# A change to a kernel

A Trainium2 kernel in Tile. Each change is traced through the code before it is run; then its result is given, and at the end why.

## The inputs

From the reference program:

~~~python
D_MODEL = 1024
BATCH = 1
SEQ = 256
DEPTH = 2
D_FF = 2816
CONV_K = 4
SSM_EXPAND = 2
SSM_INNER = SSM_EXPAND * D_MODEL
SSM_HEAD_DIM = 64
SSM_HEADS = SSM_INNER // SSM_HEAD_DIM
SSM_GROUPS = 4
SSM_STATE = 128
SSM_CONV_DIM = SSM_INNER + 2 * SSM_GROUPS * SSM_STATE
SSM_CHUNK = 128
DN_HEADS = 8
DN_HEAD_K = 128
DN_HEAD_V = 128
DN_K_DIM = DN_HEADS * DN_HEAD_K
DN_V_DIM = DN_HEADS * DN_HEAD_V
DN_CONV_DIM = 2 * DN_K_DIM + DN_V_DIM
DN_CHUNK = 64
IN_SPLIT_SIZES = (SSM_INNER, SSM_CONV_DIM, SSM_HEADS,
                  DN_CONV_DIM, DN_V_DIM, DN_HEADS, DN_HEADS,
                  D_MODEL, D_MODEL)
IN_DIM = sum(IN_SPLIT_SIZES)
EPS = 1e-6
HEAD_DIM = 64
N_HEADS_MOBA = 6
N_HEADS_MLA = 4
N_HEADS_FOX = 6
MOBA_BLOCK = 256
MOBA_TOPK = 3
MOBA_Q_BLOCK = 32
Q_BLOCK = 128
MLA_Q_RANK = 256
MLA_KV_RANK = 128
MLA_NOPE_DIM = 64
MLA_ROPE_DIM = 32
MLA_V_DIM = 64
MLA_QK_DIM = MLA_NOPE_DIM + MLA_ROPE_DIM
ROPE_THETA = 10000.0
T5_BUCKETS = 32
T5_MAX_DIST = 1024
def setup_inputs(seed=0):
    out = dict(first_inputs(seed))
    for name, value in second_inputs(seed + 1).items():
        if name != "x":
            out[name + "_2"] = value
    return out
def setup_inputs(seed=0):
    import zlib
    import numpy as np
    out = dict(_drawn_inputs(seed))
    spreads = {}
    factors = {'dn_norm': 4.252, 'ffn2_norm': 3.655, 'conv_b_2': 4.938, 'ssm_norm': 3.075}
    for name, (base, spread) in spreads.items():
        noise = np.random.default_rng([zlib.crc32(name.encode()), seed]).standard_normal(out[name].shape)
        drawn = base * np.exp(spread * noise) if base else spread * noise
        out[name] = __import__('jax').numpy.asarray(drawn.astype(out[name].dtype))
    for name, factor in factors.items():
        out[name] = (out[name] * factor).astype(out[name].dtype)
    return out
~~~

## The kernel

This version passes the check below. Parts that the changes do not touch are left out, as marked.

~~~python
import math
from contextlib import ExitStack
import numpy as np
import concourse.bass as bass
from concourse import mybir
F32 = mybir.dt.float32
F32R = mybir.dt.float32r
I32 = mybir.dt.int32
AF = mybir.ActivationFunctionType
OP = mybir.AluOpType
AX = mybir.AxisListType
PSUM = bass.MemoryType.PSUM
DRAM = bass.MemoryType.DRAM
D = 1024
S = 256
KD = D // 128
LAYERS = 2
FF = 2816
FJ = FF // 128
EPS = 1e-6
NEG = -1e30
RAW = 3
HL = 5
RSQ = (1597263007.0, 0.3123514932567423, -1.5610239475568417, 3.1839079101845655,
       -3.434151023002557, 2.498915580260239)
C_ZS, C_XBC, C_DT, C_QKV, C_ZD = 0, 2048, 5120, 5152, 8224
C_B, C_A, C_GS, C_GD = 9248, 9256, 9264, 10288
P_AQ, P_AK, P_AV, P_CQ, P_FQ, P_FK, P_FV = 0, 384, 768, 1152, 1568, 1952, 2336
LEVELS = (1, 2, 4, 8, 16, 32, 64)
def stream_plan():
    out = []
    def cm(name, l, cols):
        def f(a):
            w = a[name][l].reshape(KD, 128, -1)
            return np.stack([w[:, :, c:c + 128] for c in cols], 2).transpose(1, 0, 2, 3)
        return f, len(cols) * D // 2, len(cols) * D // 2
    def tm(name, l, c0, n, k0):
        def f(a):
            return a[name][l].reshape(KD, 128, -1)[k0:k0 + 4, :, c0:c0 + n].transpose(1, 0, 2)
        return f, 2 * n, 2 * n
    def rows(name, l, j):
        def f(a):
            w = a[name][l]
            return w.reshape(-1, 128, D)[2 * j:2 * j + 2].transpose(1, 0, 2)
        return f, D, D
    def small(l):
        def f(a):
            w = a["w_in"][l].reshape(KD, 128, -1)
            return np.concatenate([w[:, :, C_DT:C_DT + 32], w[:, :, C_B:C_B + 16]], 2).transpose(1, 0, 2)
        return f, KD * 24, KD * 24
    def lat(l):
        def f(a):
            uq = a["w_uq_2"][l].reshape(2, 128, 384).transpose(1, 0, 2).reshape(128, -1)
            return np.concatenate([uq, a["w_ukv_2"][l]], 1)
        return f, 768, 512
    def add(key, fn):
        out.append((key, fn[1:], fn[0]))
    def ffn(tag, l, w_in, w_out):
        for j in range(FJ):
            add((tag + "i", l, j), cm(w_in, l, [j * 128, FF + j * 128]))
        for j in range(FJ // 2):
            add((tag + "o", l, j), rows(w_out, l, j))
    for l in range(LAYERS):
        ffn("f1", l, "ffn1_w_in", "ffn1_w_out")
        def zd(q):
            for i in range(2):
                add(("zd", l, q, i), tm("w_in", l, C_ZD + q * 512, 512, 4 * i))
        def qkv(q):
            for h in range(4 * q, 4 * q + 4):
                add(("qk", l, h), cm("w_in", l, [C_QKV + h * 128, C_QKV + 1024 + h * 128]))
            for i in range(2):
                v = C_QKV + 2048 + (4 * q + 2 * i) * 128
                add(("v", l, q, i), cm("w_in", l, [v, v + 128]))
# ... lines 74 to 114 left out
def param_plan():
    out = []
    def vec(name, l):
        def f(a):
            return a[name][l].reshape(-1, 128).T
        return f
    def conv(name, l):
        def f(a):
            w = a[name][l]
            return w.reshape(w.shape[0], -1, 128).transpose(2, 1, 0)
        return f
    for l in range(LAYERS):
        for n in ("ffn1_norm", "mix_norm", "ffn2_norm"):
            out.append((n, l, KD, vec(n, l)))
        out.append(("ssm_conv_w", l, 96, conv("ssm_conv_w", l)))
        out.append(("ssm_conv_b", l, 24, vec("ssm_conv_b", l)))
        out.append(("dn_conv_w", l, 96, conv("dn_conv_w", l)))
        out.append(("ssm_norm", l, 16, vec("ssm_norm", l)))
        out.append(("dn_norm", l, 1, vec("dn_norm", l)))
    for l in range(LAYERS):
        for n in ("ln_mix_pre_2", "ln_ffn_pre_2"):
            out.append((n, l, KD, vec(n, l)))
        out.append(("conv_w_2", l, 132, conv("conv_w_2", l)))
        out.append(("conv_b_2", l, 44, vec("conv_b_2", l)))
        out.append(("q_norm_2", l, 2, vec("q_norm_2", l)))
        out.append(("kv_norm_2", l, 1, vec("kv_norm_2", l)))
    return out
ROWS = [(n, l, w) for l in range(LAYERS) for n, w in
        (("ssm_dt_bias", 32), ("dn_dt_bias", 8), ("ssm_a_log", 32), ("dn_a_log", 8), ("ssm_d", 32), ("b_f_2", 6))]
def constants():
    i = np.arange(128)
    f = np.float32
    c1 = [("ident", np.eye(128)), ("triu", i[:, None] <= i[None, :]), ("sl", i[:, None] > i[None, :]),
          ("ones", np.ones((128, 1)))]
    for b in LEVELS:
        bi = i // b
        c1.append((f"m{b}", (bi[None, :] % 2 == 1) & (bi[:, None] == bi[None, :] - 1)))
    c1.append(("m1t", c1[4][1].T))
    q = i[:, None]
    k2 = np.arange(256)[None, :]
    mask = np.concatenate([np.where(i[None, :] <= q, 0, NEG), np.where(k2 <= q + 128, 0, NEG)], 1)
    inv = (f(10000.0) ** (-np.arange(16, dtype=f) / f(16))).astype(f)
    ang = np.arange(S, dtype=f)[:, None] * inv[None, :]
    cs = np.stack([np.cos(ang), np.sin(ang)], 1).reshape(2, 128, 32).transpose(1, 0, 2).reshape(128, 64)
    c2 = [("mask", mask), ("cs", cs)]
    offs, o = {}, 0
    for n, a in c1 + c2:
        offs[n] = (o, a.shape[1])
        o += a.shape[1]
    n1 = sum(a.shape[1] for _, a in c1)
    arr = np.concatenate([np.asarray(a, f) for _, a in c1 + c2], 1)
    rel = 255 - np.arange(511)
    n = np.maximum(rel, 0)
    large = 16 + (np.log(np.maximum(n, 1).astype(f) / f(16)) / f(math.log(1024 / 16)) * f(16)).astype(np.int32)
    bucket = np.where(n < 16, n, np.minimum(large, 31))
    oh = np.zeros((33, 511), f)
    ok = rel >= 0
    oh[bucket[ok], np.nonzero(ok)[0]] = 1.0
    oh[32, ~ok] = NEG
    return arr, offs, n1, oh
class Ticker:
    def __init__(self):
        self.chains = []
        self.pump = None
    def add(self, gen, rate=1.0):
        self.chains.append([gen, rate, 0.0])
        return gen
    def tick(self, n=1.0):
        if self.pump:
            self.pump()
        for c in list(self.chains):
            c[2] += c[1] * n
            while c[2] >= 1.0:
                c[2] -= 1.0
                if next(c[0], self) is self:
                    self.chains.remove(c)
                    break
    def drain(self, gen):
        while any(c[0] is gen for c in self.chains):
            self.tick()
def build(tc, ws, prm_d, rows_d, big_d, cst_d, oh_d, relb_d, x_d, out_d, coff, n1, start=0, stop=99):
    nc = tc.nc
    plan, o = [], 0
    for key, halves, _ in stream_plan():
        plan.append((key, halves, o))
        o += 128 * sum(halves)
    pcol, o, NP1 = {}, 0, 0
# ... lines 202 to 206 left out
    NP = o
# ... lines 208 to 211 left out
    NR = o
    T = Ticker()
    mm = nc.tensor.matmul
# ... lines 215 to 217 left out
    gp = nc.gpsimd
    es = ExitStack()
    def pool(st, name, **kw):
        return st.enter_context(tc.tile_pool(name=name, bufs=1, reuse_waits="tile", **kw))
    P = pool(es, "persist")
    psp = pool(es, "psp", space=PSUM)
    cur = {}
    def bank(tag, bufs):
        p = psp if tag == "ch" else cur["ps"]
        return p.tile([128, 512], F32, name=tag, tag=tag, bufs=bufs)
    def mmt():
        return bank("mm", cur["mm"])
    def cht():
        return bank("ch", 2)
    def phase_psum(st, **tags):
        cur["ps"] = pool(st, "ps", space=PSUM)
        cur.update(tags)
    class Stream:
        def __init__(self):
            self.raw, self.parts = {}, {}
            self.pos = {"load": 0, "split": (0, 0), "use": 0, "free": 0}
            self.live = 0
        def begin(self, j):
            self.pos.update(load=j, split=(j, 0), use=j)
            self.freed = j
        def load(self):
            j = self.pos["load"]
            if j >= len(plan):
                return
            key, halves, off = plan[j]
            n = sum(halves)
            t = P.tile([128, 2048], F32, name="raw", tag="raw", bufs=RAW)
            nc.sync.dma_start(t[:, :n], bass.AP(tensor=ws.tensor, offset=ws.offset + off, ap=[[n, 128], [1, n]]))
            self.raw[j] = t
            self.pos["load"] += 1
        def split(self):
# ... lines 254 to 261 left out
            hi = P.tile([128, 1024], F32R, name="hi", tag="hi", bufs=HL)
            lo = P.tile([128, 1024], F32R, name="lo", tag="lo", bufs=HL)
# ... lines 264 to 273 left out
        def use(self, key):
            j = self.pos["use"]
            assert plan[j][0] == key, (plan[j][0], key)
            while len(self.parts.get(j, [])) < 2:
                assert self.split(), key
            self.pos["use"] += 1
            return j, self.parts[j]
        def done(self, j):
            del self.parts[j]
            self.live -= 2
        def ahead(self):
            for _ in range(2):
                self.split()
    W = Stream()
    last = [len(plan)]
    T.pump = lambda: W.split()
    def mm3(out, lhs, rhs, start, stop):
        mm(out, lhs[0], rhs[0], start=start, stop=False)
        mm(out, lhs[0], rhs[1], start=False, stop=False)
        mm(out, lhs[1], rhs[0], start=False, stop=stop)
    def both(pair, f):
        return f(pair[0]), f(pair[1])
    h = P.tile([128, 2, D], F32, name="h")
    cst = P.tile([128, n1], F32, name="cst")
    prm = [P.tile([128, NP1], F32, name="prm"), None]
    rows = P.tile([128, NR], F32, name="rows")
    def C(name):
        o, w = coff[name]
        return cst[:, o:o + w]
    ident, triu, sl, ones = C("ident"), C("triu"), C("sl"), C("ones")
    triu_r = P.tile([128, 128], F32R, name="triu_r")
    sl_r = P.tile([128, 128], F32R, name="sl_r")
    def bc(m, n=4):
        return m[:, None, :].to_broadcast([128, n, m.shape[1]])
    def col(s, n):
        return s[:, :, None].to_broadcast([128, s.shape[1], n])
    def v4(p):
        return p.rearrange("p (a b) -> p a b", a=4)
    def flat(p):
        return p.rearrange("p a b -> p (a b)")
    def pc(name, l, j=0, n=1):
        o = pcol[name, l] + j
        return prm[0][:, o:o + n] if o < NP1 else prm[1][:, o - NP1:o - NP1 + n]
    def rw(name, l, n):
        o = rcol[name, l]
        return rows[:, o:o + n]
    def small(w, name, bufs=4):
        return P.tile([128, w], F32, name=name, tag=f"s{w}", bufs=bufs)
    def rsqrt(ss, scale, n, bufs=2):
        x = P.tile([128, n], F32, name="rx", tag=f"rx{n}", bufs=bufs)
        y = P.tile([128, n], F32, name="ry", tag=f"ry{n}", bufs=bufs)
        t = P.tile([128, n], F32, name="rt", tag=f"rt{n}", bufs=bufs)
        r = P.tile([128, n], F32, name="rr", tag=f"rr{n}", bufs=bufs)
# ... lines 327 to 335 left out
    def tmp(n=512):
        return P.tile([128, 512], F32, name="tmp", tag="tmp", bufs=2)[:, :n]
    def mean_rsqrt(src, scale):
        ss = small(2, "ss")
        for n in range(2):
            act(tmp(), src[n], AF.Square, accum_out=ss[:, n:n + 1])
        s1 = small(1, "s1")
        v.tensor_add(s1, ss[:, 0:1], ss[:, 1:2])
        return rsqrt(s1, scale, 1)
    def hs(t, n):
        return h[:, t, n * 512:(n + 1) * 512]
# ... lines 347 to 365 left out
    def next_norm(t, wname, l):
        if t == 0:
            nx["xT"] = [P.tile([128, KD, 256], F32R, name=f"xT{i}", tag=f"xT{i}") for i in range(2)]
        nx[t] = T.add(norm_gen(nx["xT"], t, wname, l))
    def cm_view(parts, k):
        return both(parts[k // 4], lambda s: s.rearrange("p (k a c) -> p k a c", k=4, a=2)[:, k % 4])
    def cm_stream(keys, xT, use, lead=0, pl=None):
        if lead:
            ww = [W.use(k) for k in keys[:lead]]
            q = [pl.tile([128, 2, 256], F32, name="lead", tag="lead", bufs=lead) for _ in ww]
# ... lines 376 to 408 left out
        def half(pp, ww, i, t, n):
            for kk in range(4):
                k = 4 * i + kk
                mm3(pp[t][:, :n], both(xT, lambda x: x[:, k, t * 128:(t + 1) * 128]),
                    both(ww[i][1][kk // 2], lambda s: s[:, (kk % 2) * n:(kk % 2 + 1) * n]), k == 0, k == KD - 1)
                if kk % 2:
                    T.tick(n / 512)
# ... lines 416 to 435 left out
    def out_stream(keys, lhs, done, lead=0, tail=2, ready=None):
        acc = [[mmt() for _ in range(2)] for _ in range(2)]
        n = len(keys)
        def part(j, parts, t):
            for kk in range(2):
                k = 2 * j + kk
                L = lhs(k, t)
                for c in range(2):
                    mm3(acc[t][c], L, both(parts[kk], lambda s: s[:, c * 512:(c + 1) * 512]),
                        k == 0, k == 2 * n - 1)
                T.tick()
        def block(j0, j1, first, fin):
            ww = [W.use(keys[j]) for j in range(j0, j1)]
            for t in range(2):
                if first and ready:
                    ready(t)
                for j, w in enumerate(ww):
                    part(j0 + j, w[1], t)
                    if t == 1:
                        W.done(w[0])
                if fin:
                    done(t, acc[t])
# ... lines 458 to 463 left out
    def splitter(pl, src, tag):
        made = {}
        def make(k):
            if k in made or k >= src.shape[1]:
                return
            hi = pl.tile([128, 256], F32R, name="lh", tag=tag + "h", bufs=4)
            lo = pl.tile([128, 256], F32R, name="ll", tag=tag + "l", bufs=4)
            act(hi, src[:, k], AF.Copy)
            v.tensor_sub(lo, src[:, k], hi.bitcast(F32))
            made[k] = (hi, lo)
        def lhs(k, t):
            for kk in range(k, k + 3):
                make(kk)
            return both(made[k], lambda s: s[:, t * 128:(t + 1) * 128])
        return lhs
    def add_h(scale, after):
        def f(t, pp):
            for n in range(2):
                v.scalar_tensor_tensor(hs(t, n), pp[n], scale, hs(t, n), op0=OP.mult, op1=OP.add)
            after(t)
        return f
    def post_h(lnrow, after):
        def f(t, pp):
            r = mean_rsqrt(pp, 1.0 / D)
            for n in range(2):
                x = tmp()
                v.scalar_tensor_tensor(x, pp[n], r, lnrow[:, n * 512:(n + 1) * 512], op0=OP.mult, op1=OP.mult)
                v.tensor_add(hs(t, n), hs(t, n), x)
            after(t)
        return f
    def glu_pool(st):
        F = pool(st, "ffn")
        g = [F.tile([128, FJ, 256], F32R, name=f"g{i}") for i in range(2)]
        def put(j, a, b):
            f = F.tile([128, 256], F32, name="gf", tag="gf", bufs=2)
            v.tensor_mul(f, a, b)
            act(g[0][:, j, :], f, AF.Copy)
            v.tensor_sub(g[1][:, j, :], f, g[0][:, j, :].bitcast(F32))
        return F, put, lambda k, t: both(g, lambda s: s[:, k, t * 128:(t + 1) * 128])
    def row_tile(pl, i):
        t = pl.tile([128, D], F32, name="row")
        nc.scalar.dma_start(t, bass.AP(tensor=big_d.tensor, offset=big_d.offset + i * D, ap=[[0, 128], [1, D]]))
        return t
    def ffn(tag, l, after):
        with ExitStack() as st:
# ... lines 509 to 512 left out
                def after(t):
                    r = mean_rsqrt([hs(t, 0), hs(t, 1)], 1.0 / D)
                    for n in range(2):
                        v.scalar_tensor_tensor(hs(t, n), hs(t, n), r, row[:, n * 512:(n + 1) * 512],
                                               op0=OP.mult, op1=OP.mult)
                    nxt(t)
            def use(j, p):
                sg = F.tile([128, 256], F32, name="sg", tag="sg", bufs=2)
                act(sg, p[:, :256], AF.Silu)
                put(j, sg, p[:, 256:])
            cm_stream([(tag + "i", l, j) for j in range(FJ)], nx["xT"], use, 2, F)
            out_stream([(tag + "o", l, j) for j in range(FJ // 2)], lhs, add_h(0.5, after))
    def softplus(pl, x, n):
        e = pl.tile([128, n], F32, name="spe", tag=f"spe{n}")
        s = pl.tile([128, n], F32, name="sps", tag=f"sps{n}")
        q = pl.tile([128, n], F32, name="spq", tag=f"spq{n}")
        act(e, x, AF.Abs)
        act(e, e, AF.Exp, scale=-1.0)
# ... lines 531 to 533 left out
        v.tensor_mul(q, s, s)
        v.tensor_scalar(e, q, 1.0 / 17, None, op0=OP.mult)
        for m in (15, 13, 11, 9, 7, 5, 3):
            v.scalar_tensor_tensor(e, e, 1.0 / m, q, op0=OP.add, op1=OP.mult)
        v.scalar_tensor_tensor(e, e, 1.0, s, op0=OP.add, op1=OP.mult)
        v.tensor_scalar(s, x, 0.0, None, op0=OP.max)
        v.scalar_tensor_tensor(s, e, 2.0, s, op0=OP.mult, op1=OP.add)
        return s
    def conv(dsts, p, ws, K, biases):
        for a in range(2):
            act(dsts[a], p[:, a * 256:(a + 1) * 256], AF.Identity, bias=biases[a], scale=ws[a][:, K - 1:K])
        for s in range(1, K):
            for a in range(2):
                v.scalar_tensor_tensor(dsts[a][:, s:], p[:, a * 256:(a + 1) * 256 - s], ws[a][:, K - 1 - s:K - s],
                                       dsts[a][:, s:], op0=OP.mult, op1=OP.add)
    def mixer(l, after):
        xT = nx["xT"]
        st = ExitStack()
        M = pool(st, "mix")
        st_in, st_ssd, st_dn = ExitStack(), ExitStack(), ExitStack()
        phase_psum(st_in, mm=4)
        B_ = pool(st_ssd, "ssd")
        N_ = pool(st_dn, "dn", side="right")
        ydT = M.tile([128, 8, 256], F32, name="ydT")
        ysT = M.tile([128, 16, 256], F32, name="ysT")
        flags = set()
        def wait(f):
            while f not in flags:
                yield
        def until(f):
            while f not in flags:
                T.tick()
        def dnb(c):
            return bank(f"dn{c}", 1)
        sp_ = {}
        def small_cols():
            j, parts = W.use(("small", l))
            p = cht()
            for t in range(2):
                for k in range(KD):
# ... lines 574 to 576 left out
            x = M.tile([128, 96], F32, name="x48")
            xv, pv = x.rearrange("p (t c) -> p t c", t=2), p[:, :96].rearrange("p (t c) -> p t c", t=2)
            v.tensor_add(xv[:, :, 0:32], pv[:, :, 0:32], bc(rw("ssm_dt_bias", l, 32), 2))
            v.tensor_scalar(xv[:, :, 32:40], pv[:, :, 32:40], -1.0, None, op0=OP.mult)
            v.tensor_add(xv[:, :, 40:48], pv[:, :, 40:48], bc(rw("dn_dt_bias", l, 8), 2))
            s = softplus(M, x, 96).rearrange("p (t c) -> p t c", t=2)
            ea = M.tile([128, 40], F32, name="ea")
            act(ea, rw("ssm_a_log", l, 40), AF.Exp)
            lg = M.tile([128, 2, 40], F32, name="lg")
            v.scalar_tensor_tensor(lg[:, :, 0:32], s[:, :, 0:32], -1.0, bc(ea[:, 0:32], 2), op0=OP.mult, op1=OP.mult)
            v.scalar_tensor_tensor(lg[:, :, 32:40], s[:, :, 40:48], -1.0, bc(ea[:, 32:40], 2),
                                   op0=OP.mult, op1=OP.mult)
            lgh = M.tile([128, 2, 40], F32R, name="lgh")
            lgl = M.tile([128, 2, 40], F32, name="lgl")
            v.tensor_copy(lgh, lg)
            v.tensor_sub(lgl, lg, lgh.bitcast(F32))
            beta = M.tile([128, 2, 8], F32, name="beta")
            act(beta, s[:, :, 32:40], AF.Exp, scale=-1.0)
            dt = M.tile([128, 2, 32], F32, name="dt")
            v.tensor_copy(dt, s[:, :, 0:32])
            p = cht()
            mm(p[:, :40], triu, lg[:, 1, :], start=True, stop=True)
            eG = M.tile([128, 40], F32, name="eG")
            act(eG, p[:, :40], AF.Exp)
            sp_.update(lgp=(lgh.bitcast(F32), lgl), beta=beta, dt=dt, eG=eG)
        def seg(mask, c0, c):
            out = []
            for i in range(2):
                t = B_.tile([128, 4, 128], F32R, name="seg", tag=f"seg{i}")
                for a in range(4):
                    gp.tensor_scalar(t[:, a, :], mask, sp_["lgp"][i][:, c, c0 + a:c0 + a + 1], None, op0=OP.mult)
                out.append(flat(t))
            return out
        EA, EM, DTE, E, DTS = {}, {}, {}, {}, {}
        def exp_dn(q):
            EA[q] = N_.tile([128, 2, 4, 128], F32, name="eA", tag="eA")
            EM[q] = N_.tile([128, 2, 4, 128], F32, name="eM", tag="eM")
            DTE[q] = N_.tile([128, 4], F32, name="dte", tag="dte")
            for c in range(2):
                for (e, fix, mask) in ((EA, sl_r, triu), (EM, triu_r, sl)):
                    sg = seg(mask, 32 + 4 * q, c)
                    yield
                    p = cht()
                    mm(p, fix, sg[0], start=True, stop=False)
                    mm(p, fix, sg[1], start=False, stop=True)
                    yield
                    act(flat(e[q][:, c]), p, AF.Exp)
                    if c == 0 and e is EA:
                        gp.tensor_copy(DTE[q], EA[q][:, 0, :, 127])
                    gp.tensor_mul(e[q][:, c], e[q][:, c], bc(mask))
        def exp_ssd(g):
            E[g] = B_.tile([128, 2, 8, 128], F32, name="E", tag="E")
            DTS[g] = B_.tile([128, 8], F32, name="dts", tag="dts")
            for c in range(2):
                for b in range(2):
                    sg = seg(triu, 8 * g + 4 * b, c)
                    yield
                    p = cht()
                    mm(p, sl_r, sg[0], start=True, stop=False)
                    mm(p, sl_r, sg[1], start=False, stop=True)
                    yield
                    act(flat(E[g][:, c, 4 * b:4 * b + 4]), p, AF.Exp)
            gp.tensor_copy(DTS[g], E[g][:, 0, :, 127])
            yield
        QK, VT, ZD = {}, {}, {}
        def dn_chain(q):
            qk, vT = QK[q], VT[q]
            beta, eG = sp_["beta"], sp_["eG"]
            hq = 4 * q
            p = dnb(0)
            for i in range(4):
                sq = N_.tile([128, 512], F32, name="sq", tag="sq")
                act(sq, flat(qk[:, i]), AF.Square)
                yield
                for a in range(2):
                    for c in range(2):
                        j = c * 8 + a * 4 + i
                        mm(p[:, j:j + 1], sq[:, a * 256 + c * 128:a * 256 + (c + 1) * 128], ones[:, 0:1],
                           start=True, stop=True)
            yield
            ssq = N_.tile([128, 16], F32, name="ssq", tag="ssq")
            v.tensor_copy(ssq, p[:, :16])
            r = rsqrt(ssq, 1.0, 16, 1).rearrange("p (c a h) -> p c a h", c=2, a=2)
            sc = N_.tile([128, 5, 2, 4], F32, name="sc", tag="sc")
# ... lines 661 to 668 left out
            bv = N_.tile([128, 2, 4, 128], F32, name="bv", tag="bv")
            kdec = N_.tile([128, 4, 128], F32, name="kdec", tag="sq")
            UU = {}
            def mm4(c, f):
                p = dnb(c)
                for i in range(4):
                    a, b = f(i)
                    mm(p[:, i * 128:(i + 1) * 128], a, b, start=True, stop=True)
                return v4(p)
            def tr4(c, f):
                p = dnb(c)
                for i in range(4):
                    tr(p[:, i * 128:(i + 1) * 128], f(i), ident)
                return v4(p)
            def half(c):
# ... lines 684 to 706 left out
                U = UU[c] = N_.tile([128, 4, 128], F32, name="U", tag=f"U{c}")
                L = N_.tile([128, 4, 128], F32, name="L", tag=f"L{c}")
                X = N_.tile([128, 4, 128], F32, name="X", tag=f"X{c}")
                p = tr4(c, lambda i: Mm[:, i])
                gp.tensor_mul(L, Mm, bc(C("m1t")))
                gp.tensor_sub(L, bc(ident), L)
                yield
                v.tensor_mul(X, p, bc(C("m1")))
# ... lines 715 to 730 left out
            def out_norm(c, o):
                zd = ZD[q, c]
                ss = N_.tile([128, 4], F32, name="oss", tag="oss", bufs=2)
# ... lines 734 to 757 left out
            vn = N_.tile([128, 4, 128], F32, name="vn", tag="X0")
# ... lines 759 to 763 left out
            S1 = N_.tile([128, 4, 128], F32, name="S1", tag="L0")
            v.tensor_copy(S1, p)
            o0 = N_.tile([128, 4, 128], F32, name="o0", tag="U0")
# ... lines 767 to 773 left out
            o1 = N_.tile([128, 4, 128], F32, name="o1", tag="L1")
# ... lines 775 to 780 left out
            vn1 = N_.tile([128, 4, 128], F32, name="vn1", tag="X1")
# ... lines 782 to 792 left out
        BC, XS, ZS = {}, {}, {}
        def ssd_chain(g):
            bcT, xs = BC[g], XS[g]
            dt, eG = sp_["dt"], sp_["eG"]
            hg = 8 * g
            D8 = rw("ssm_d", l, 32)[:, hg:hg + 8]
            xdt = B_.tile([128, 2, 8, 64], F32, name="xdt", tag="xdt")
            y = B_.tile([128, 2, 8, 64], F32, name="y", tag="y")
            xe = B_.tile([128, 8, 64], F32, name="xe", tag="xe")
            Bt = B_.tile([128, 128], F32, name="Bt", tag="Bt")
            sst = B_.tile([128, 512], F32, name="sst", tag="sst")
            def v8(p):
                return p.rearrange("p (a b) -> p a b", a=8)
            for c in range(2):
                cs = slice(c * 128, (c + 1) * 128)
                p, p2 = cht(), cht()
                mm(p[:, :128], bcT[:, 0, cs], bcT[:, 1, cs], start=True, stop=True)
                if c == 0:
                    tr(p[:, 128:256], bcT[:, 0, cs], ident)
                for i in range(4):
                    tr(p2[:, i * 128:(i + 1) * 128], xs[:, i, cs], ident)
                yield
                cbm = B_.tile([128, 128], F32, name="cbm", tag="cbm", bufs=2)
                v.tensor_mul(cbm, p[:, :128], triu)
                if c == 0:
                    v.tensor_copy(Bt, p[:, 128:256])
                v.tensor_mul(xdt[:, c], v8(p2), col(dt[:, c, hg:hg + 8], 64))
                v.tensor_mul(y[:, c], v8(p2), col(D8, 64))
                v.tensor_mul(E[g][:, c], E[g][:, c], bc(cbm, 8))
                if c == 0:
                    gp.tensor_mul(xe, xdt[:, 0], col(DTS[g], 64))
                yield
            for c in range(2):
                p = cht()
                for i in range(8):
                    mm(p[:, i * 64:(i + 1) * 64], E[g][:, c, i], xdt[:, c, i], start=True, stop=True)
                if c == 0:
                    p2 = cht()
                    mm(p2, Bt, flat(xe), start=True, stop=True)
                yield
                v.tensor_add(y[:, c], y[:, c], v8(p))
                if c == 0:
                    act(sst, p2, AF.Copy)
                yield
            p = cht()
            mm(p, bcT[:, 1, 128:256], sst, start=True, stop=True)
            yield
            v.tensor_mul(xe, v8(p), col(eG[:, hg:hg + 8], 64))
            gp.tensor_add(y[:, 1], y[:, 1], xe)
            yield
# ... lines 843 to 859 left out
        def silu_dn(q):
            yield from wait(("qk", q))
            for i in range(4):
                act(flat(QK[q][:, i]), flat(QK[q][:, i]), AF.Silu)
            for i in range(2):
                s = flat(VT[q][:, 2 * i:2 * i + 2])
                act(s, s, AF.Silu)
            for c in range(2):
                act(ZD[q, c], ZD[q, c], AF.Silu)
            flags.add(("silu_dn", q))
            yield
        def silu_ssd(g):
            yield from wait(("zs", g))
            act(flat(BC[g]), flat(BC[g]), AF.Silu)
            for i in range(2):
                s = flat(XS[g][:, 2 * i:2 * i + 2])
                act(s, s, AF.Silu)
            for c in range(2):
                act(ZS[g, c], ZS[g, c], AF.Silu)
            flags.add(("silu_ssd", g))
            yield
        def main_chain():
# ... lines 882 to 884 left out
            for g in range(4):
                yield from silu_ssd(g)
                yield from wait(("ssd", g))
                if g < 3:
                    yield from exp_ssd(g + 1)
            yield from wait(("dn", 0))
            yield from exp_dn(1)
            flags.add("exp")
            yield from wait(("zd", 1))
            yield from silu_dn(1)
        def dn_all():
            for q in range(2):
                yield from wait(("silu_dn", q))
                yield from dn_chain(q)
        def ssd_all():
            for g in range(4):
                yield from wait(("silu_ssd", g))
                yield from ssd_chain(g)
        def zd_stream(q, lead):
            def use(t, p):
                z = ZD[q, t] = N_.tile([128, 512], F32, name="zd", tag="zd", bufs=2)
                act(z, p, AF.Copy)
                if t == 1:
                    flags.add(("zd", q))
            tm_stream([([("zd", l, q, i) for i in range(2)], 512, use)], xT, lead)
        def qkv(q):
            QK[q] = N_.tile([128, 4, 2, 256], F32, name="qk", tag="qk")
            VT[q] = N_.tile([128, 4, 256], F32, name="vT", tag="vT")
            w = pc("dn_conv_w", l, 0, 96)
            def use(j, p):
                if j < 4:
                    ct, dst = [8 * a + 4 * q + j for a in range(2)], [QK[q][:, j, a] for a in range(2)]
                else:
                    ct = [16 + 4 * q + 2 * (j - 4) + a for a in range(2)]
                    dst = [VT[q][:, 2 * (j - 4) + a] for a in range(2)]
                conv(dst, p, [w[:, 4 * c:4 * c + 4] for c in ct], 4, [0.0, 0.0])
                if j == 5:
                    flags.add(("qk", q))
            cm_stream([("qk", l, 4 * q + j) for j in range(4)] + [("v", l, q, i) for i in range(2)], xT, use)
        def xbc(g):
            BC[g] = B_.tile([128, 2, 256], F32, name="bc", tag="bc")
            XS[g] = B_.tile([128, 4, 256], F32, name="xs", tag="xs")
            wc, wb = pc("ssm_conv_w", l, 0, 96), pc("ssm_conv_b", l, 0, 24)
            def use(j, p):
                if j == 0:
                    ct, dst = [16 + 4 * a + g for a in range(2)], [BC[g][:, a] for a in range(2)]
                else:
                    ct = [4 * g + 2 * (j - 1) + a for a in range(2)]
                    dst = [XS[g][:, 2 * (j - 1) + a] for a in range(2)]
                conv(dst, p, [wc[:, 4 * c:4 * c + 4] for c in ct], 4, [wb[:, c:c + 1] for c in ct])
            cm_stream([("bc", l, g)] + [("x", l, g, i) for i in range(2)], xT, use)
            def usez(t, p):
                z = ZS[g, t] = B_.tile([128, 512], F32, name="zs", tag="zs", bufs=2)
                act(z, p, AF.Copy)
                if t == 1:
                    flags.add(("zs", g))
# ... lines 941 to 957 left out
        O = pool(st_ssd, "mixo")
        G = [O.tile([128, 2, D], F32, name=f"gate{s}") for s in range(2)]
        def useg(s, n):
            def f(t, p):
                act(G[s][:, t, n * 512:(n + 1) * 512], p, AF.Tanh, scale=0.5)
            return f
        tm_stream([([("gate", l, 2 * s + n, i) for i in range(2)], 512, useg(s, n)) for s in range(2) for n in range(2)], xT)
        mg = O.tile([128, 2, D], F32, name="mg")
        def done_s(t, pp):
            for n in range(2):
                s = slice(n * 512, (n + 1) * 512)
                v.scalar_tensor_tensor(mg[:, t, s], G[0][:, t, s], 1.0, pp[n], op0=OP.add, op1=OP.mult)
# ... lines 970 to 973 left out
        Q = pool(st_dn, "mixq", side="right")
        mT = [Q.tile([128, KD, 256], F32R, name=f"mT{i}") for i in range(2)]
        mt = {}
        def merge_gen(t):
            yield
            yield
            for b in range(2):
                p = cht()
                for k in range(4):
                    tr(p[:, k * 128:(k + 1) * 128], mg[:, t, (4 * b + k) * 128:(4 * b + k + 1) * 128], ident)
                hi, lo = (m[:, 4 * b:4 * b + 4, t * 128:(t + 1) * 128] for m in mT)
                act(hi, v4(p), AF.Copy, scale=0.5)
                v.scalar_tensor_tensor(lo, v4(p), 0.5, hi.bitcast(F32), op0=OP.mult, op1=OP.subtract)
                yield
        def done_d(t, pp):
            for n in range(2):
                s = slice(n * 512, (n + 1) * 512)
                x = tmp()
                v.scalar_tensor_tensor(x, G[1][:, t, s], 1.0, pp[n], op0=OP.add, op1=OP.mult)
                v.tensor_add(mg[:, t, s], mg[:, t, s], x)
            mt[t] = T.add(merge_gen(t))
# ... lines 995 to 1003 left out
    def block2_setup():
        K2 = blk["K"] = pool(es, "blk2")
        c2 = K2.tile([128, cst_d.shape[1] - n1], F32, name="c2")
        nc.scalar.dma_start(c2, cst_d[:, n1:])
        prm[1] = K2.tile([128, NP - NP1], F32, name="prm2")
        nc.scalar.dma_start(prm[1], prm_d[:, NP1:])
        blk["mask"], blk["cs"] = c2[:, :384], c2[:, 384:448]
        blk["bias"] = K2.tile([128, 6, 384], F32, name="bias")
    def bias_gen(A):
        DR = pool(es, "dram", space=DRAM)
        rb = A.tile([33, 6, 128], F32, name="rb")
        oh = A.tile([33, 511], F32, name="oh")
        tab = A.tile([32, 6], F32, name="tab")
# ... lines 1017 to 1020 left out
        d = DR.tile([7, 128 * 512], F32, name="skew")
        yield
        for i in range(6):
# ... lines 1024 to 1026 left out
            e = A.tile([128, 512], F32, name="be", tag="lg0")
# ... lines 1028 to 1036 left out
    def attn(l, after):
        st, st2 = ExitStack(), ExitStack()
        Z = pool(st2, "attno")
        A = pool(st, "attn")
        phase_psum(st, mm=3)
        xT = nx["xT"]
        mask, cs = blk["mask"], blk["cs"].rearrange("p (t a b) -> p t a b", t=2, a=2)
        flags = set()
        def wait(f):
            while f not in flags:
                yield
        row = row_tile(Z, 1 + 2 * l)
        onesm = A.tile([128, 128], F32, name="onesm")
        gp.memset(onesm, 1.0)
        lat = A.tile([128, 2, 416], F32, name="lat")
        fv = A.tile([128, 2, 390], F32, name="fv")
        av = A.tile([128, 2, 384], F32, name="av")
        qk = {n: A.tile([128, 3, 256], F32, name=n) for n in ("aq", "ak", "fq", "fk")}
        ao = Z.tile([128, 2, D], F32, name="ao")
        lf = {}
        def fox_prep():
            yield from wait("fv")
            x = A.tile([128, 12], F32, name="lfx")
            xv = x.rearrange("p (t c) -> p t c", t=2)
# ... lines 1061 to 1065 left out
            sg = A.tile([128, 2, 6, 128], F32, name="sg")
# ... lines 1067 to 1072 left out
        ML = {}
        def mla_prep():
            yield from wait("lat")
            j, parts = blk["latw"]
            lT = [A.tile([128, 3, 256], F32R, name=f"lT{i}") for i in range(2)]
            ss = A.tile([128, 4], F32, name="lss")
# ... lines 1079 to 1099 left out
            qf = A.tile([128, 2, 4, 96], F32, name="qf")
            kf = A.tile([128, 2, 4, 96], F32, name="kf")
            vb = A.tile([128, 2, 4, 64], F32, name="vb")
            uq, ukv = parts
            for t in range(2):
# ... lines 1105 to 1116 left out
                rp = A.tile([128, 5, 32], F32, name="rp", tag="rp", bufs=2)
                ro = A.tile([128, 5, 32], F32, name="ro", tag="ro", bufs=2)
                rt = A.tile([128, 5, 32], F32, name="rt2", tag="rt2", bufs=2)
# ... lines 1120 to 1132 left out
            qT = A.tile([96, 4, 256], F32, name="qT")
            kT = A.tile([96, 4, 256], F32, name="kT")
# ... lines 1135 to 1145 left out
        def head(lane, hd):
# ... lines 1147 to 1150 left out
                def val(t):
                    return ML["vb"][:, t, i, :]
# ... lines 1153 to 1156 left out
                def val(t):
                    return vt[:, t, 64 * i:64 * i + 64]
# ... lines 1159 to 1169 left out
            lg = A.tile([128, 512], F32, name="lg", tag=f"lg{lane}")
# ... lines 1171 to 1174 left out
            mx = A.tile([128, 6], F32, name="mx", tag=f"mx{lane}")
# ... lines 1176 to 1186 left out
            pt = A.tile([128, 384], F32, name="pt", tag=f"pt{lane}")
# ... lines 1188 to 1202 left out
        def lane_gen(lane):
            while queue:
                kind, hd = queue.pop(0)
                for f in need[kind]:
                    yield from wait(f)
                yield from head(lane, hd)
        def prep():
            if l == 0:
                yield from bias_gen(A)
            flags.add("bias")
            yield from fox_prep()
            yield from mla_prep()
            lanes.extend(T.add(lane_gen(i)) for i in range(3))
        lanes = []
        T.add(prep())
        def use_cq(t, p):
            act(lat[:, t, :], p[:, :416], AF.Copy)
            if t == 1:
                flags.add("cq")
        def use_fv(t, p):
            act(fv[:, t, :], p[:, :390], AF.Copy)
            if t == 1:
                flags.add("fv")
        def use_av(t, p):
            act(av[:, t, :], p[:, :384], AF.Copy)
            if t == 1:
                flags.add("av")
        def use_qk(kind):
            def f(j, p):
                act(qk[kind + "q"][:, j], p[:, 0:256], AF.Copy, scale=0.125)
                act(qk[kind + "k"][:, j], p[:, 256:512], AF.Copy)
                if j == 2:
                    flags.add(kind + "qk")
            return f
# ... lines 1237 to 1246 left out
        phase_psum(st2, mm=6)
        Y = pool(st2, "attnT")
        aoT = [Y.tile([128, KD, 256], F32R, name=f"aoT{i}") for i in range(2)]
        tg = {}
        def trans(t):
            for b in range(2):
                p = cht()
                for k in range(4):
                    tr(p[:, k * 128:(k + 1) * 128], ao[:, t, (4 * b + k) * 128:(4 * b + k + 1) * 128], ident)
                hi, lo = (m[:, 4 * b:4 * b + 4, t * 128:(t + 1) * 128] for m in aoT)
                act(hi, v4(p), AF.Copy)
                v.tensor_sub(lo, v4(p), hi.bitcast(F32))
                yield
# ... lines 1260 to 1264 left out
    def conv_ffn(l, after):
        with ExitStack() as st:
# ... lines 1267 to 1270 left out
            def use(j, p):
                u = F.tile([128, 2, 256], F32, name="u", tag="u", bufs=2)
                ct = [FJ * a + j for a in range(2)]
                conv([u[:, 0], u[:, 1]], p, [wc[:, 3 * c:3 * c + 3] for c in ct], 3, [wb[:, c:c + 1] for c in ct])
                act(u[:, 0], u[:, 0], AF.Gelu_apprx_tanh)
                put(j, u[:, 0], u[:, 1])
# ... lines 1277 to 1286 left out
    begins = {"f1i": "f1", "zd": "mix", "f2i": "f2", "cq": "att", "up": "cff"}
    for i, (key, _, _) in enumerate(plan):
        first.setdefault((begins.get(key[0]), key[1]), i)
    with tc.manual_schedule():
        for t in range(2):
            nc.sync.dma_start(h[:, t, :], x_d[t * 128:(t + 1) * 128, :])
        nc.scalar.dma_start(cst, cst_d[:, :n1])
        nc.scalar.dma_start(prm[0], prm_d[:, :NP1])
        nc.scalar.dma_start(rows, bass.AP(tensor=rows_d.tensor, offset=rows_d.offset, ap=[[0, 128], [1, NR]]))
        v.tensor_copy(triu_r, triu)
        v.tensor_copy(sl_r, sl)
        end = min(stop, len(phases))
        W.begin(first[phases[start][0], phases[start][1]])
        if end < len(phases):
            last[0] = first[phases[end][0], phases[end][1]]
        def finish(t):
            nc.sync.dma_start(out_d[t * 128:(t + 1) * 128, :], h[:, t, :])
        def after(i):
            if i + 1 >= end:
                return finish
            k, l, n = phases[i + 1]
            return lambda t: next_norm(t, n, l)
# ... lines 1309 to 1312 left out
        for i in range(start, end):
            if i == 5 and end > 6:
                block2_setup()
            k, l, _ = phases[i]
            run[k](l, after(i))
    es.close()
def pack(inputs):
    a = {k: np.asarray(x) for k, x in inputs.items()}
    ws = np.concatenate([np.ascontiguousarray(f(a)).reshape(-1) for _, _, f in stream_plan()])
    prm = np.concatenate([np.ascontiguousarray(f(a)).reshape(128, -1) for _, _, _, f in param_plan()], 1)
    rows = np.concatenate([a[n][l].reshape(-1) for n, l, _ in ROWS])[None, :]
    big = np.stack([a["final_norm"], a["ln_mix_post_2"][0], a["ln_ffn_post_2"][0],
                    a["ln_mix_post_2"][1], a["ln_ffn_post_2"][1]], 0)
    cst, coff, n1, oh = constants()
    arrays = {"ws": ws, "prm": prm, "rows": rows, "big": big, "cst": cst, "oh": oh,
              "relb": a["rel_bias_2"], "x": a["x"].reshape(S, D)}
    return {k: np.ascontiguousarray(x) for k, x in arrays.items()}, coff, n1
def kernel(**inputs):
# ... lines 1331 to 1336 left out
    for name in ("ws", "prm", "rows", "big", "cst", "oh", "relb", "x"):
        a = packed[name]
        arrays[f"in_{name}_dram"] = a
        args.append(nc.dram_tensor(f"in_{name}_dram", a.shape, mybir.dt.from_np(a.dtype), kind="ExternalInput").ap())
    args.append(nc.dram_tensor("out_0_dram", (1, S, D), F32, kind="ExternalOutput").ap())
# ... lines 1342 to 1347 left out
~~~

## The check

Each version is built for the chip and then run in the instruction-level simulator with its race detector on. The run must end, and the outputs must be finite and agree with the reference within bounds. A version can fail by a data race, a semaphore race, a deadlock, NaN or inf, wrong values, a read of memory that it has not written, or a refusal by the build. The simulator fills memory that was never written with NaN and refuses most reads of bytes that still belong to an earlier tile. Tile gives a tile its slot at its first write; tiles of one tag take their slots in the order in which the code first writes them, while other ready work may be reordered; a deadlock over slots is found when the kernel is built.

## Change 1, to the kernel above

~~~diff
--- before.py
+++ after.py
@@ -1,5 +1,5 @@
 import math
-from contextlib import ExitStack
+from contextlib import ExitStack, nullcontext
 import numpy as np
 import concourse.bass as bass
 from concourse import mybir
@@ -19,6 +19,7 @@
 FJ = FF // 128
 EPS = 1e-6
 NEG = -1e30
+MANUAL = False
 RAW = 3
 HL = 5
 RSQ = (1597263007.0, 0.3123514932567423, -1.5610239475568417, 3.1839079101845655,
@@ -146,10 +147,17 @@
     f = np.float32
     c1 = [("ident", np.eye(128)), ("triu", i[:, None] <= i[None, :]), ("sl", i[:, None] > i[None, :]),
           ("ones", np.ones((128, 1)))]
+    c1.append(("ml", np.where(i[:, None] <= i[None, :], 0, NEG)))
+    c1.append(("ms", np.where(i[:, None] > i[None, :], 0, NEG)))
+    ind = np.zeros((128, 40))
+    for j in range(40):
+        ind[[j, 64 + j], j] = 1
+    c1.append(("ind", ind))
+    m1 = len(c1)
     for b in LEVELS:
         bi = i // b
         c1.append((f"m{b}", (bi[None, :] % 2 == 1) & (bi[:, None] == bi[None, :] - 1)))
-    c1.append(("m1t", c1[4][1].T))
+    c1.append(("m1t", c1[m1][1].T))
     q = i[:, None]
     k2 = np.arange(256)[None, :]
     mask = np.concatenate([np.where(i[None, :] <= q, 0, NEG), np.where(k2 <= q + 128, 0, NEG)], 1)
@@ -177,7 +185,7 @@
         self.chains = []
         self.pump = None
     def add(self, gen, rate=1.0):
-        self.chains.append([gen, rate, 0.0])
+        self.chains.append([gen, rate if MANUAL else 400.0, 0.0])
         return gen
     def tick(self, n=1.0):
         if self.pump:
@@ -301,12 +309,16 @@
         o, w = coff[name]
         return cst[:, o:o + w]
     ident, triu, sl, ones = C("ident"), C("triu"), C("sl"), C("ones")
-    triu_r = P.tile([128, 128], F32R, name="triu_r")
-    sl_r = P.tile([128, 128], F32R, name="sl_r")
+    ident_r = P.tile([128, 128], F32R, name="ident_r")
+    mask_lr = P.tile([128, 128], F32R, name="mask_lr")
+    mask_sr = P.tile([128, 128], F32R, name="mask_sr")
+    ind = P.tile([104, 40], F32R, name="ind")
+    nind = P.tile([104, 40], F32R, name="nind")
     def bc(m, n=4):
         return m[:, None, :].to_broadcast([128, n, m.shape[1]])
     def col(s, n):
         return s[:, :, None].to_broadcast([128, s.shape[1], n])
+    mask_l, mask_s = bc(mask_lr), bc(mask_sr)
     def v4(p):
         return p.rearrange("p (a b) -> p a b", a=4)
     def flat(p):
@@ -551,7 +563,7 @@
         st = ExitStack()
         M = pool(st, "mix")
         st_in, st_ssd, st_dn = ExitStack(), ExitStack(), ExitStack()
-        phase_psum(st_in, mm=4)
+        phase_psum(st_in, mm=3)
         B_ = pool(st_ssd, "ssd")
         N_ = pool(st_dn, "dn", side="right")
         ydT = M.tile([128, 8, 256], F32, name="ydT")
@@ -586,10 +598,6 @@
             v.scalar_tensor_tensor(lg[:, :, 0:32], s[:, :, 0:32], -1.0, bc(ea[:, 0:32], 2), op0=OP.mult, op1=OP.mult)
             v.scalar_tensor_tensor(lg[:, :, 32:40], s[:, :, 40:48], -1.0, bc(ea[:, 32:40], 2),
                                    op0=OP.mult, op1=OP.mult)
-            lgh = M.tile([128, 2, 40], F32R, name="lgh")
-            lgl = M.tile([128, 2, 40], F32, name="lgl")
-            v.tensor_copy(lgh, lg)
-            v.tensor_sub(lgl, lg, lgh.bitcast(F32))
             beta = M.tile([128, 2, 8], F32, name="beta")
             act(beta, s[:, :, 32:40], AF.Exp, scale=-1.0)
             dt = M.tile([128, 2, 32], F32, name="dt")
@@ -598,44 +606,50 @@
             mm(p[:, :40], triu, lg[:, 1, :], start=True, stop=True)
             eG = M.tile([128, 40], F32, name="eG")
             act(eG, p[:, :40], AF.Exp)
-            sp_.update(lgp=(lgh.bitcast(F32), lgl), beta=beta, dt=dt, eG=eG)
-        def seg(mask, c0, c):
-            out = []
+            cum = M.tile([104, 256], F32R, name="cum")
+            gp.memset(cum[32:64].bitcast(F32), 0.0)
+            p = cht()
+            for o in (0, 64):
+                for c in range(2):
+                    mm(p[o:o + 40, c * 128:(c + 1) * 128], lg[:, c, :], triu, start=True, stop=True)
+            v.tensor_copy(cum[0:40], p[0:40, :256])
+            hi2 = M.tile([104, 256], F32R, name="hi2")
+            v.tensor_copy(hi2[64:104], p[64:104, :256])
+            v.tensor_sub(cum[64:104], p[64:104, :256], hi2[64:104].bitcast(F32))
+            sp_.update(cum=cum, beta=beta, dt=dt, eG=eG)
+        def decay(p, h0, rows_first, mask):
+            pv = p.rearrange("p (h c l) -> p h c l", h=2, c=2)
+            s0, s1 = (ind, nind) if not rows_first else (nind, ind)
+            cum = sp_["cum"]
+            mm(p, ident_r, mask, start=True, stop=False)
             for i in range(2):
-                t = B_.tile([128, 4, 128], F32R, name="seg", tag=f"seg{i}")
-                for a in range(4):
-                    gp.tensor_scalar(t[:, a, :], mask, sp_["lgp"][i][:, c, c0 + a:c0 + a + 1], None, op0=OP.mult)
-                out.append(flat(t))
-            return out
+                mm(pv[:, i].rearrange("p c l -> p (c l)"), s0[:, h0 + i:h0 + i + 1].to_broadcast([104, 128]), cum,
+                   start=False, stop=False)
+            for c in range(2):
+                mm(pv[:, :, c], cum[:, c * 128:(c + 1) * 128], s1[:, h0:h0 + 2, None].to_broadcast([104, 2, 128]),
+                   start=False, stop=c == 1)
         EA, EM, DTE, E, DTS = {}, {}, {}, {}, {}
         def exp_dn(q):
             EA[q] = N_.tile([128, 2, 4, 128], F32, name="eA", tag="eA")
             EM[q] = N_.tile([128, 2, 4, 128], F32, name="eM", tag="eM")
             DTE[q] = N_.tile([128, 4], F32, name="dte", tag="dte")
-            for c in range(2):
-                for (e, fix, mask) in ((EA, sl_r, triu), (EM, triu_r, sl)):
-                    sg = seg(mask, 32 + 4 * q, c)
+            for b in range(2):
+                for e, rf, mask in ((EA, False, mask_l), (EM, True, mask_s)):
+                    p = bank("ex", 1)
+                    decay(p, 32 + 4 * q + 2 * b, rf, mask)
                     yield
-                    p = cht()
-                    mm(p, fix, sg[0], start=True, stop=False)
-                    mm(p, fix, sg[1], start=False, stop=True)
-                    yield
-                    act(flat(e[q][:, c]), p, AF.Exp)
-                    if c == 0 and e is EA:
-                        gp.tensor_copy(DTE[q], EA[q][:, 0, :, 127])
-                    gp.tensor_mul(e[q][:, c], e[q][:, c], bc(mask))
+                    act(e[q][:, :, 2 * b:2 * b + 2].rearrange("p c h l -> p h c l"),
+                        p.rearrange("p (h c l) -> p h c l", h=2, c=2), AF.Exp)
+            gp.tensor_copy(DTE[q], EA[q][:, 0, :, 127])
         def exp_ssd(g):
             E[g] = B_.tile([128, 2, 8, 128], F32, name="E", tag="E")
             DTS[g] = B_.tile([128, 8], F32, name="dts", tag="dts")
-            for c in range(2):
-                for b in range(2):
-                    sg = seg(triu, 8 * g + 4 * b, c)
-                    yield
-                    p = cht()
-                    mm(p, sl_r, sg[0], start=True, stop=False)
-                    mm(p, sl_r, sg[1], start=False, stop=True)
-                    yield
-                    act(flat(E[g][:, c, 4 * b:4 * b + 4]), p, AF.Exp)
+            for b in range(4):
+                p = bank("ex", 1)
+                decay(p, 8 * g + 2 * b, False, mask_l)
+                yield
+                act(E[g][:, :, 2 * b:2 * b + 2].rearrange("p c h l -> p h c l"),
+                    p.rearrange("p (h c l) -> p h c l", h=2, c=2), AF.Exp)
             gp.tensor_copy(DTS[g], E[g][:, 0, :, 127])
             yield
         QK, VT, ZD = {}, {}, {}
@@ -812,13 +826,11 @@
                 for i in range(4):
                     tr(p2[:, i * 128:(i + 1) * 128], xs[:, i, cs], ident)
                 yield
-                cbm = B_.tile([128, 128], F32, name="cbm", tag="cbm", bufs=2)
-                v.tensor_mul(cbm, p[:, :128], triu)
                 if c == 0:
                     v.tensor_copy(Bt, p[:, 128:256])
                 v.tensor_mul(xdt[:, c], v8(p2), col(dt[:, c, hg:hg + 8], 64))
                 v.tensor_mul(y[:, c], v8(p2), col(D8, 64))
-                v.tensor_mul(E[g][:, c], E[g][:, c], bc(cbm, 8))
+                v.tensor_mul(E[g][:, c], E[g][:, c], bc(p[:, :128], 8))
                 if c == 0:
                     gp.tensor_mul(xe, xdt[:, 0], col(DTS[g], 64))
                 yield
@@ -1287,14 +1299,17 @@
     begins = {"f1i": "f1", "zd": "mix", "f2i": "f2", "cq": "att", "up": "cff"}
     for i, (key, _, _) in enumerate(plan):
         first.setdefault((begins.get(key[0]), key[1]), i)
-    with tc.manual_schedule():
+    with tc.manual_schedule() if MANUAL else nullcontext():
         for t in range(2):
             nc.sync.dma_start(h[:, t, :], x_d[t * 128:(t + 1) * 128, :])
         nc.scalar.dma_start(cst, cst_d[:, :n1])
         nc.scalar.dma_start(prm[0], prm_d[:, :NP1])
         nc.scalar.dma_start(rows, bass.AP(tensor=rows_d.tensor, offset=rows_d.offset, ap=[[0, 128], [1, NR]]))
-        v.tensor_copy(triu_r, triu)
-        v.tensor_copy(sl_r, sl)
+        v.tensor_copy(ident_r, ident)
+        v.tensor_copy(mask_lr, C("ml"))
+        v.tensor_copy(mask_sr, C("ms"))
+        v.tensor_copy(ind, C("ind")[:104])
+        v.tensor_scalar(nind, C("ind")[:104], -1.0, None, op0=OP.mult)
         end = min(stop, len(phases))
         W.begin(first[phases[start][0], phases[start][1]])
         if end < len(phases):
~~~

### Trace

1. Hunks in order.
 - `nullcontext`, `MANUAL = False`: the schedule mode.
 - `constants`: adds `ml`, `ms` (128 columns each) and `ind` (40); `m1t` index becomes `m1`.
 - `Ticker.add`: rate becomes 400.
 - Persistent tiles: `triu_r`, `sl_r` go; `ident_r`, `mask_lr`, `mask_sr`, `ind`, `nind` come.
 - `phase_psum(st_in, mm=3)`.
 - `small_cols`: `lgh`, `lgl` go; `cum`, `hi2` come, with four matmuls into one `ch` bank.
 - `seg` is replaced by `decay`; `exp_dn` and `exp_ssd` use bank tag `ex`.
 - `ssd_chain`: `cbm` goes and E is multiplied by PSUM directly.
 - Setup: conditional manual schedule and new copies.

2. Constants. Before, `c1[4]` was `m1`, after ident, triu, sl, ones. Now `m1 = len(c1)` is 4 + 3 = 7, and `c1[7]` is the first LEVELS entry, again `m1`. All new entries lie before `n1`, so the DMA of `cst_d[:, :n1]` brings them in. Growth is 296 columns, 1184 bytes. `C("ind")[:104]` holds ones at rows j and 64+j, highest 64+39 = 103. That fits.

3. Are all 104 rows of `cum` written before `decay` reads them? The memset writes rows 32..63, then `tensor_copy(cum[0:40], ...)` overwrites 0..39, then `tensor_sub` writes 64..103. Union: 0..39, 40..63 (zeros), 64..103. The overlap 32..39 is a GpSimd write followed by a VectorE write to one tile, which dependency tracking orders in code order. No NaN reaches the K=104 contraction.

4. The matmuls into `p[o:o+40, ...]`: o=0 starts at partition 0, o=64 at partition 64, both allowed column-tile starts in the Trainium skill's TensorE page. o=0 touches quadrants 0 and 1, o=64 touches 2 and 3. The c=1 start clears bits, not the finished c=0 data, and nothing accumulates afterwards. Columns are 0..127 and 128..255. Reads `p[0:40]` and `p[64:104]` hit only written partitions. `hi2` is used only at rows 64..103, the rows written. GpSimd touches only SBUF here.

5. Is the sign right? At `decay` with `rows_first=False`: s0=ind, so term one for head i is out[m,(c,l)] = hi(l)+lo(l) = G(l), 256 columns. Term two has stationary `cum[:, c*128:...]` and moving -indicator, so out[m,h,l] = -G(m). The sum is G(l)-G(m). The old form was sum over k of (k>m)(k<=l) lg[k], the same for l>=m. `ml` is 0 exactly there. For EM: s0=nind, s1=ind gives G(m)-G(l); old: k<=m and k>l, the same for m>l, and `ms` is 0 there. Matches.

6. Bank layout. `(h c l)` gives h stride 256, c stride 128. `pv[:, 0]` covers 0..255, `pv[:, 1]` 256..511. `pv[:, :, 0]` covers 0..127 and 256..383; c=1 covers the rest. Each element gets mask, one term each. The first matmul starts and covers all 512, so every later one accumulates. The last has stop on only half the columns; the Trainium skill's PSUM page states that `last_mm` has no observable effect, and the activation follows the last matmul by dependency. Some builder strictness about that flag cannot be seen.

7. Masked entries: 0 × -1e30 products are zeros, the diagonal gives about -1e30, finite. Adding G leaves it there; Exp gives 0. No inf. This replaces the products with `bc(mask)` and the `triu` factor in `cbm`, so E × raw `p[:, :128]` is zero below the diagonal.

8. Precision: does cancellation hurt? G is split hi plus rounded residual, so the error is near fp32 rounding of |G| up to 128 steps of decay. For |G| of hundreds the exponent error is about 1e-5 to 1e-4. This is weaker than the segment sum but small. The reference bound is not printed.

9. Head indices. `exp_ssd`: b=3 gives 8g+6, 8g+7, at g=3 30 and 31. `exp_dn`: q=1,b=1 gives 38, 39. Output `e[q][:, :, 2b:2b+2]` is c,h,l, rearranged to h,c,l, agreeing with p. All four (E: eight) heads are filled over b. DTE and DTS read column 127, unmasked for every m, after the activations.

10. Banks in the input phase: ch 2 + mm 3 + dn0 1 + dn1 1 + ex 1 = 8. Previously 2+4+2 = 8. `ex` is used only by the exponent generators, reached from the one main chain (part left out), each tile closed by its `act` before the next. Can mm=3 starve a stream? `attn` runs `tm` and `cm` streams with mm=3 already; their bodies are partly left out. Whether the PSUM phase changes before `exp_dn(1)` lies in left-out lines; the `exp` flag existed because `seg` lived in `B_`, and the faster chains reach it earlier in ticks.

11. Rate 400: `tick` runs a chain until it finishes or uses its quota. A chain waiting on a flag merely spins. Could a chain see a dictionary entry too soon? `dn_chain` and `ssd_chain` are behind `silu_*` flags, those behind `qk`, `zd`, `zs`; each flag is added after the last write of its use function. While `ssd_chain` holds two `ch` banks no other chain here can name a third: the exponent chains now use `ex`, and `dn_chain` uses `dn0` and `dn1`. No cycle appears.

12. `v.tensor_mul(E, E, bc(p...,8))` has one PSUM tensor input, the allowed number. `p` is read by VectorE only, after TensorE's writes. Dropping `cbm` removes no wait another line needs.

13. Operand legality. `mm(p, ident_r, mask)` has 512 columns on both sides, though shapes are [128,512] and [128,4,128]; a zero-step moving operand fits the access pattern. The stationary broadcast is zero-step too, both F32R. The memset of `cum` through a float32 view is a possible objection by a rounding check; the value is zero and the Trainium skill does not say.

14. Space: persistent tiles grow 1184+512+320 = 2016 bytes; `mix` grows 2048-640 = 1408; `ssd` shrinks 4096+1024 = 5120. The input phase falls. The phases outside the mixer grow by 2 KiB, and the mixer's later part, with `mixo` and `mix` open, by 3424 bytes; their totals cannot be formed with lines left out.

15. Weighing: algebra, coverage, banks and indices all close. The riskiest new access is the 104-row read of `cum`, closed by `gp.memset(cum[32:64].bitcast(F32), 0.0)`. Remaining doubt lies in a build objection or a slot cycle under the automatic schedule. The forecast is a pass.

Verdict before the run: it passes the check (chance of passing: 73 in 100).

### Result

The version deadlocked.

~~~text
DeadlockException: Deadlock detected!
Tile lh_6182 (needed by I-6184, InstActivation from kernel.py::483) is waiting for a slot of tag 'sh' of pool 'mixo' (bufs=4); all of that tag's slots are held by lh_6132, lh_6136, lh_6140, lh_6156.
Tile hi_6192 (needed by I-6194, InstActivation from kernel.py::272) is waiting for a slot of tag 'hi' (without tag= or offset=, a tile's tag is its name) of pool 'persist' (bufs=5); all of that tag's slots are held by hi_6075, hi_6097, hi_6109, hi_6150, hi_6166.
Tile mm_6131 (needed by I-6173, InstMatmult from kernel.py::299) is waiting for a slot of tag 'mm' (without tag= or offset=, a tile's tag is its name) of pool 'ps' (bufs=3); all of that tag's slots are held by mm_6128, mm_6129, mm_6130.
Tile raw_6196 (needed by I-6197, InstDMACopy from kernel.py::258) is waiting for a slot of tag 'raw' (without tag= or offset=, a tile's tag is its name) of pool 'persist' (bufs=3); all of that tag's slots are held by raw_6067, raw_6101, raw_6154.
If the tiles on a line above must be live at the same time, raise bufs= for their tag or give some of them another tag.
  line 1358, in kernel: with _tile.TileContext(nc) as tc:
~~~

## Trying a fix

The message's third line is the root: mm_6131, needed by matmul I-6173, waits while mm_6128, mm_6129 and mm_6130 hold all 3 slots. `out_stream` makes four accumulators, `acc = [[mmt() for _ in range(2)] for _ in range(2)]`, and its last block likely runs both `t` halves before either chain over k ends. `phase_psum(st_in, mm=3)` lets only three live, so the first matmul into the fourth waits on sums whose later matmuls need slots behind it. Tag `sh` (4 held), `hi` (5) and `raw` (3) then fill up behind that. The change lowered `mm` from 4 to pay for `ex`. Four accumulators plus `dn0`, `dn1` and two `ch` fill all 8 banks, so `ex` must go; `ch` carried these short exponent tiles before. The attention output stream already has `mm=6`.

~~~diff
--- before.py
+++ after.py
@@ -564,5 +564,5 @@
         M = pool(st, "mix")
         st_in, st_ssd, st_dn = ExitStack(), ExitStack(), ExitStack()
-        phase_psum(st_in, mm=3)
+        phase_psum(st_in, mm=4)
         B_ = pool(st_ssd, "ssd")
         N_ = pool(st_dn, "dn", side="right")
@@ -636,5 +636,5 @@
             for b in range(2):
                 for e, rf, mask in ((EA, False, mask_l), (EM, True, mask_s)):
-                    p = bank("ex", 1)
+                    p = cht()
                     decay(p, 32 + 4 * q + 2 * b, rf, mask)
                     yield
@@ -646,5 +646,5 @@
             DTS[g] = B_.tile([128, 8], F32, name="dts", tag="dts")
             for b in range(4):
-                p = bank("ex", 1)
+                p = cht()
                 decay(p, 8 * g + 2 * b, False, mask_l)
                 yield
~~~

Four `mm` slots hold all of `acc`, and the banks come to 2 + 4 + 1 + 1 = 8. Each `decay` tile takes one `ch` slot and is freed by its own `act`, which needs no later `ch` tile, so two slots suffice. What the deadlock may have hidden remains: the memset of `cum` through a float32 view, and stop flags that cover half a bank. These lower the chance moderately. Chance of passing: 82 in 100.

The patched version passed the check.

The run confirms that four `mm` slots with `ch` carrying the exponents build and pass; nothing was run on a chip. The patch cures the fault and gives up the separate `ex` bank, so exponent tiles again share two `ch` slots. The cause's "its last block likely runs both `t` halves before either chain over k ends" is a guess and is false: in the printed `block`, under `if fin:`, `done(t, acc[t])` closes t=0 before t=1 starts. Blocks before the last hold all four open.

## Why change 1 failed

A tile that accumulates across blocks keeps its slot until `done` reads it, so a tag needs a slot for each sum open at once. In `block`, `done(t, acc[t])` runs only `if fin`; in a block that is not the last, t=1 needs `acc[1][1]` while both tiles of `acc[0]` wait for later keys. The calls of `block` are left out, but its arguments `first` and `fin` indicate that a stream runs more than one. The message's pool 'mixo', which only `mixer` makes in the printed code, places the stream there. Before the change, `phase_psum(st_in, mm=4)` gave exactly the four slots.

On a chip. The build stops while the instructions are being ordered, so no program exists and nothing reaches a chip.

The trace in hindsight. Step 10 went wrong. It asked "Can mm=3 starve a stream?" and closed the question with "`attn` runs `tm` and `cm` streams with mm=3 already", although `out_stream` was not among those streams. It added up banks but never counted the accumulators live at once, 2 × 2 in the printed `acc` line. That `mixer` has such streams is indicated by its `done_s(t, pp)` and `done_d(t, pp)`, which read `pp[n]` for two n, the form in which `done(t, acc[t])` calls them. `attn` itself calls `phase_psum(st2, mm=6)` after its mm=3 phase, a printed hint that a later stream needs more. Step 11's "No cycle appears" looked only at `ch` banks in the chains, so it was too wide. Step 15 left "a slot cycle under the automatic schedule" as a vague doubt.

To carry over. When a change lowers the `bufs` of a PSUM tag to free a bank, count for every stream that runs under that pool how many tiles of the tag stay open at once, accumulators first. A bank sum of 8 shows only that the pools fit.
